# A change to a kernel

A Trainium2 kernel in raw Bass. Each change is traced through the code before it is run; then its result is given, and at the end why.

## The inputs

From the reference program:

~~~python
D_MODEL = 1024
BATCH = 1
SEQ = 256
DEPTH = 2
BRANCH_WIDTH = 512
N_BRANCHES = 3
SWA_Q_HEADS = 8
SWA_KV_HEADS = 2
SWA_GROUP = SWA_Q_HEADS // SWA_KV_HEADS
SWA_HEAD_DIM = BRANCH_WIDTH // SWA_Q_HEADS
WINDOW = 128
N_BUCKETS = 32
MAX_DISTANCE = 128
CONV_CHANNELS = BRANCH_WIDTH
CONV_WIDTH = 31
MLA_HEADS = 8
MLA_Q_RANK = 256
MLA_KV_RANK = 128
MLA_NOPE_DIM = 64
MLA_ROPE_DIM = 32
MLA_V_DIM = BRANCH_WIDTH // MLA_HEADS
ROPE_THETA = 10000.0
Q_BLOCK = 128
D_FF = 4 * D_MODEL
EPS = 1e-6
NEG_INF = -1e30
IN_SPLIT_SIZES = (
    SWA_Q_HEADS * SWA_HEAD_DIM,
    SWA_KV_HEADS * SWA_HEAD_DIM,
    SWA_KV_HEADS * SWA_HEAD_DIM,
    2 * CONV_CHANNELS,
    MLA_Q_RANK,
    MLA_KV_RANK,
    MLA_ROPE_DIM,
    N_BRANCHES * D_MODEL,
)
IN_COLS = sum(IN_SPLIT_SIZES)
IN_SPLIT_POINTS = tuple(sum(IN_SPLIT_SIZES[: i + 1]) for i in range(len(IN_SPLIT_SIZES) - 1))
DEPTH_2 = 1
GRID_W = 64
CTX_LEN = 256
H_RET = 4
RET_DK = 128
RET_DV = 128
RET_W = H_RET * RET_DV
def setup_inputs(seed=0):
    out = dict(first_inputs(seed))
    for name, value in second_inputs(seed + 1).items():
        if name != "x":
            out[name + "_2"] = value
    return out
def setup_inputs(seed=0):
    import zlib
    import numpy as np
    out = dict(_drawn_inputs(seed))
    spreads = {}
    factors = {'swa_sinks': 5.902,
     'g_q_norm': 4.025,
     'g_kv_norm': 3.303,
     'b_conv_ln': 3.579,
     'norm_mix_post_2': 4.203,
     'norm_ffn_post_2': 6.246,
     'gdn_a_log_2': 2.812,
     'ret_gn_w_2': 4.008,
     'gdn_norm_w_2': 4.677}
    for name, (base, spread) in spreads.items():
        noise = np.random.default_rng([zlib.crc32(name.encode()), seed]).standard_normal(out[name].shape)
        drawn = base * np.exp(spread * noise) if base else spread * noise
        out[name] = jnp.asarray(drawn.astype(out[name].dtype))
    for name, factor in factors.items():
        out[name] = (out[name] * factor).astype(out[name].dtype)
    return out
~~~

## The kernel

This version passes the check below. Parts that the changes do not touch are left out, as marked.

~~~python
from contextlib import ExitStack
import numpy as np
import concourse.bass as bass
import concourse.mybir as mybir
ALU = mybir.AluOpType
ACT = mybir.ActivationFunctionType
AX = mybir.AxisListType
F32 = mybir.dt.float32
I32 = mybir.dt.int32
F32R = mybir.dt.float32r
P = 128
D = 1024
T = 256
KT = D // P
LAYERS = 2
# ... lines 16 to 19 left out
N_BUCKETS = 32
FF_TILES = 32
SEG = ((0, 128), (128, 384))
CHUNK = 4096
SLOTS = 4
MOD_CHUNKS = 12
LAYER_CHUNKS = 32
# ... lines 27 to 29 left out
EXPERTS = 64
# ... lines 31 to 60 left out
ORDER_OF_UNITS = unit_order()
# ... lines 62 to 83 left out
LP_COLS = _at
# ... lines 85 to 149 left out
def at(l, per_layer, n):
    return l * per_layer + n
def build(nc, stream, experts, params_once, params_layer, consts, positions, ctx_t, x_t, small, wt_rows, out):
    with ExitStack() as ctx:
        def sb(name, shape, dt=F32):
            return ctx.enter_context(nc.sbuf_tensor(name, shape, dt))
        def sem(name):
            return ctx.enter_context(nc.semaphore(name))
        ps = ctx.enter_context(nc.psum_tensor("ps", [P, 8, 512], F32))
# ... lines 159 to 163 left out
        xT = sb("xT", [P, KT, T])
# ... lines 165 to 167 left out
        lay_all = sb("lay_all", [P, LAYERS, LP_COLS])
        ones = sb("ones", [P, P])
        modT = sb("modT", [P, 48, 2])
        def carve(at_, *dims):
            n = int(np.prod(dims))
            v = arena[:, at_:at_ + n]
            if len(dims) == 1:
                return v
            names = "abc"[:len(dims)]
            return v.rearrange(f"p ({' '.join(names)}) -> p {' '.join(names)}", **dict(zip(names, dims)))
# ... lines 178 to 197 left out
        sq_in = carve(26112, KT, T)
        ARENA_AT = SLOTS * CHUNK
        slot_raw = [placed(f"slot_{n}", CHUNK * n, [CHUNK], F32) for n in range(SLOTS)]
# ... lines 201 to 203 left out
        hm_lo = placed("h_mlp_rest", ARENA_AT + 23552, [KT, T])
        ff_hi = placed("ff_rounded", ARENA_AT, [FF_TILES, T])
# ... lines 206 to 211 stand in the diff
        bias = sb("bias", [P, HEADS, 384])
        rope_at = -(-nc.sbuf_base // 32) * 32
# ... lines 214 to 223 left out
        esum = sb("esum", [P, 3, 4])
# ... lines 225 to 235 left out
        def V_(name, k):
            return vec[:, VP[name] + k:VP[name] + k + 1]
# ... lines 238 to 243 stand in the diff
        free = [sem(f"bank_free_{b}") for b in range(2)]
        v_chain = sem("vector_step")
        a_chain = sem("scalar_step")
        s_ones = sem("ones_set")
# ... lines 248 to 251 left out
        s_x = sem("x_loaded")
        s_reach = sem("bias_masks_ready")
        s_bf = sem("bias_tiles_full")
        s_bc = sem("bias_tiles_copied")
# ... lines 256 to 261 stand in the diff
        s_cn = sem("latents_normed")
# ... lines 263 to 309 left out
        def wait_chunk(pe, l, c):
            pe.wait_ge(landed[c % SLOTS], at(l, 16 * LAYER_CHUNKS // SLOTS, 16 * (c // SLOTS + 1)))
        NCHUNK = MOD_CHUNKS + LAYERS * LAYER_CHUNKS + MIX_CHUNKS
        LAYER_AT = MOD_CHUNKS
        MIX_AT = MOD_CHUNKS + LAYERS * LAYER_CHUNKS
        MOD_FIRST = 4
        RK, RV, GK, GV, RQ, GQ, MIX_REST = (MIX_AT + c for c in range(7))
        ORDER = [LAYER_AT + c for c in range(LAYERS * LAYER_CHUNKS)]
        ORDER += [c for c in range(MOD_FIRST)] + [RK, 4, RQ, GK, 5, GQ, 6, GV, 7, RV, 8, 9, 10, 11]
        ORDER += [c for c in range(MIX_REST, NCHUNK)]
        assert sorted(ORDER) == list(range(NCHUNK))
# ... lines 321 to 340 left out
        def store_bias(sp):
            sp.wait_ge(s_bc, 6)
            rows = bias_rows.rearrange("(q g) h k -> q (g h) k", g=QG)
            for j in range(QG):
                for i in range(6):
                    src = bias_tile(i)[N_BUCKETS * j:N_BUCKETS * (j + 1), :]
                    if i < 2:
                        q0 = 4 * (QG * i + j)
                        dst = rows[q0:q0 + 4, :, 0:128].rearrange("q g k -> g q k")
                        sp.dma_start(dst, src.rearrange("p (q k) -> p q k", q=4)).then_inc(s_bs, 16)
                    else:
                        q0 = 2 * (QG * (i - 2) + j)
                        dst = rows[q0:q0 + 2, :, 128:384].rearrange("q g k -> g q k")
                        sp.dma_start(dst, src.rearrange("p (q k) -> p q k", q=2)).then_inc(s_bs, 16)
        def load_bias(sp):
            sp.wait_ge(s_bs, 16 * 6 * QG)
            sp.dma_start(bias[:, :, :], bias_rows).then_inc(s_bl, 16)
# ... lines 358 to 372 left out
        ctxT = bias[:, :, :].rearrange("p h k -> p (h k)")[:, 0:KT * T].rearrange("p (k t) -> p k t", k=KT)
        sq_x = carve(23552, KT, T)
# ... lines 375 to 380 stand in the diff
        buf = [[carve(12036 + 3072 * d + 512 * n, RH, C) for n in range(6)] for d in range(2)]
# ... lines 382 to 441 left out
        part = [work[0:EXPERTS, 620 + n:621 + n] for n in range(4)]
# ... lines 443 to 480 left out
        STEPS = [(q, s) for q in range(2) for s in range(2)]
# ... lines 482 to 488 stand in the diff
        F2 += ["gcol", "rkv100", "rkv101", "oret2", "oret3"]
        for q, s in STEPS:
            for d in range(2):
                F2 += [f"Gr{q}{s}{d}"]
            for d in range(2):
                F2 += [f"KK{q}{s}{d}", f"Br{q}{s}{d}"]
            if q:
                F2 += [f"KQ{q}{s}{d}" for d in range(2)]
            i = STEPS.index((q, s))
            F2 += [f"early{3 * i}"] if i else ["early0", "early1"]
            for n in range(4):
                F2 += [f"U{n}_{q}{s}{d}" for d in range(2)]
                if n == 0:
                    F2 += [f"early{3 * i + 1}"] if i else []
                    continue
                F2 += [f"W{w}{n}_{q}{s}{d}" for w in range(2) for d in range(2)]
                for d in range(2):
                    F2 += ([f"XU{n}_{q}{s}{d}"] if n < 3 else []) + [f"UX{n}_{q}{s}{d}"]
            F2 += [f"w{q}{s}{d}" for d in range(2)] + [f"v{q}{s}{d}" for d in range(2)]
            if q:
                F2 += [f"Gq{q}{s}{d}" for d in range(2)] + [f"o{q}{s}{d}" for d in range(2)]
            F2 += [f"S{q}{s}{d}" for d in range(2)] + [f"early{3 * i + 2}"]
        F2 += [f"ga{i}" for i in range(2, 6)] + ["ryT0", "ryT1", "gyT0", "gyT1", "ga6", "ga7"]
        F2 += [f"wr{i}" for i in range(4)] + [f"wg{i}" for i in range(4)] + [f"wo{i}" for i in range(4)] + ["mnorm", "fnorm"]
        F2_AT = {name: n for n, name in enumerate(F2)}
        assert len(F2_AT) == len(F2)
# ... lines 515 to 521 stand in the diff
            "combined", "h2_rounded", "silu_done", "gathered_copied", "hidden_copied", "y_by_scalar",
            "h2_rest", "routing", "expert_hidden_ready", "picks_ready", "gives_ready", "y_by_vector",
            "scalar_step_2", "loads2",
# ... lines 525 to 540 left out
        def in_wait(pe, n, c):
            if ENTRIES[n][1] == "main":
                main_wait(pe, n, c)
            elif c == 0:
# ... lines 545 to 560 left out
        def main_free(eng, n, c):
# ... lines 562 to 568 left out
            elif used_by == 1 or m == 0:
# ... lines 570 to 572 left out
        def E_(name):
            return events[name]
        def b2(name):
            return F2_AT[name] % 8
        def bank2(name, *dims):
            v = ps[:, b2(name), :]
            return v if not dims else v.rearrange("p (a b) -> p a b", a=dims[0])
        def room(pe, name):
            if F2_AT[name] >= 8:
                pe.wait_ge(free2[b2(name)], F2_AT[name] // 8)
        def got(eng, name):
            eng.wait_ge(full2[b2(name)], F2_AT[name] // 8 + 1)
        def read(eng, name):
            eng.sem_inc(free2[b2(name)], 1)
# ... lines 587 to 592 left out
        def second_tensor(pe):
            pend = [SLOTS - 1]
            chunk_at = [LAYERS * LAYER_CHUNKS]
            ones_m = ones[:, :]
            def mul(o, lhs, rhs, start, stop, **kw):
                mm = nc.tensor.matmul(o, lhs, rhs, start=start, stop=stop, **kw)
                if pend and start and not stop:
                    mm.then_inc(used[pend.pop()], 1)
                return mm
            def take():
                c = chunk_at[0]
                chunk_at[0] += 1
                pe.wait_ge(landed[c % SLOTS], 16 * (c // SLOTS + 1))
                return slot_raw[c % SLOTS][:, :]
# ... lines 607 to 609 left out
            def done(mm, name):
                mm.then_inc(full2[b2(name)], 1)
            def stats(name, src, nk, n, o=0):
                room(pe, name)
# ... lines 614 to 625 stand in the diff
                for k in range(KT):
                    j = k % 4
                    mm = mul(bank2(f"m{i}", 4)[32 * j:32 * j + 32], csil_w[:, k, :], w[:, k], k < 4, k >= 4)
                done(mm, f"m{i}")
                spent()
            def turn_mod(name, first):
                room(pe, name)
                for i in range(first, first + 4):
                    pe.wait_ge(E_("mod_rows"), i + 1)
                    for f in range(4):
                        o = 2 * (4 * (i - first) + f)
# ... lines 637 to 650 stand in the diff
                    room(pe, f"{nm}{t}")
                    if nm == "rk" and t == 2:
                        pe.wait_ge(E_("normed"), 2)
                    for k in range(KT):
                        if nm == "rk" and t == 0 and k % 2 == 0:
                            pe.wait_ge(E_("modulated"), k // 2 + 1)
                        mm = mul(bank2(f"{nm}{t}"), hT[:, k, t * P:(t + 1) * P], w[:, k * 512:(k + 1) * 512], k == 0, k == KT - 1)
                    done(mm, f"{nm}{t}")
            def conv_features(nm):
                w = take()
                for h in range(4):
                    room(pe, f"{nm}{h}")
                    for k in range(KT):
                        mm = mul(bank2(f"{nm}{h}"), w[:, (h * KT + k) * P:(h * KT + k + 1) * P], hT[:, k, :], k == 0, k == KT - 1)
                    done(mm, f"{nm}{h}")
                spent()
            def features(names, w, rhs, nk, o=0):
                for i, name in enumerate(names):
                    room(pe, name)
                    for j in range(2):
                        for k in range(nk):
                            a = o + ((2 * i + j) * nk + k) * P
                            mm = mul(bank2(name, 2)[:, j, :], w[:, a:a + P], rhs(k), k == 0, k == nk - 1)
                    done(mm, name)
            def unit_sums(names, src, first):
                for i, name in enumerate(names):
                    pe.wait_ge(E_("unit_squares"), first + i)
                    room(pe, name)
                    done(nc.tensor.matmul(bank2(name), ones_m, src[:, i, :, :].rearrange("p h d -> p (h d)"), start=True, stop=True), name)
            def turned(name, src):
                room(pe, name)
                for h in range(4):
                    mm = nc.tensor.transpose(bank2(name)[:, h * P:(h + 1) * P], src(h), T_("ident", P))
# ... lines 684 to 693 left out
            token_tiles("rk", take(), range(4))
            spent()
            mod_chunk(4)
# ... lines 697 to 699 left out
            mod_chunk(5)
            features(["gqA", "gqB"], take(), xh, KT)
            spent()
            mod_chunk(6)
            conv_features("gv")
            mod_chunk(7)
            room(pe, "gab")
            for t in range(4):
                for k in range(KT):
                    mm = mul(bank2("gab")[:, 16 * t:16 * t + 16], hT[:, k, t * P:(t + 1) * P], w_small[:, 16 * k:16 * k + 16], k == 0, k == KT - 1)
# ... lines 710 to 718 left out
            pe.wait_ge(E_("heads_ready"), 1)
# ... lines 720 to 724 left out
            pe.wait_ge(E_("heads_ready"), 2)
# ... lines 726 to 877 left out
            def squares_part(first):
                def part(k):
                    pe.wait_ge(E_("squares"), first + k // 2)
                    return sq_post[:, k, :]
# ... lines 882 to 887 left out
            for b in range(8):
                pe.wait_ge(free2[b], (len(F2) - b + 7) // 8)
# ... lines 890 to 892 left out
        def experts_tensor(pe):
            mm = nc.tensor.matmul
            ones_m = ones[:, :]
# ... lines 896 to 905 left out
            for t in range(2):
                for k in range(KT):
                    pe.wait_ge(E_("modulated"), 5 + k // 2)
# ... lines 909 to 983 left out
            def rows_of(i, j):
                _, _, first, width = unit_parts(ORDER_OF_UNITS[i])[j]
# ... lines 986 to 1053 left out
        def mod_row(i):
            if i < MOD_FIRST:
                return carve(24364 + 512 * i, 512)
            return (bflat[:, 2048:2560], bflat[:, 2560:3072], rope_cs[:, :, :].rearrange("p a t -> p (a t)"), T_("causal", 512))[i % 4]
        def second_scalar(act):
            link = Step(act, E_("scalar_step_2"))
            A = nc.scalar.activation
# ... lines 1061 to 1067 stand in the diff
            def copy_mod(i):
                got(act, f"m{i}")
                if i >= 2 * MOD_FIRST:
                    act.wait_ge(E_("mod_turned"), i - MOD_FIRST + 1)
# ... lines 1072 to 1086 stand in the diff
            act.wait_ge(E_("normed"), 1)
            for k in range(KT):
                z = A(hT[:, k, 0:T], hT[:, k, 0:T], ACT.Identity, bias=modT[:, k, 1:2], scale=gmix[:, 0, k:k + 1])
                if k % 2:
                    z.then_inc(E_("modulated"), 1)
            act.wait_ge(E_("loads2"), 48)
# ... lines 1093 to 1097 left out
            for t in range(4):
                got(act, f"rk{t}")
                link(A(kr[:, t, :, :].rearrange("p h d -> p (h d)"), bank2(f"rk{t}"), ACT.Copy, scale=float(C ** -0.5)))
                read(act, f"rk{t}")
            act.sem_inc(E_("copied"), 1)
            copy_mod(4)
            for t in (2, 3):
                got(act, f"rq{t}")
                link(nc.scalar.copy(qr[:, t - 2, :, :].rearrange("p h d -> p (h d)"), bank2(f"rq{t}")))
                read(act, f"rq{t}")
# ... lines 1108 to 1112 left out
            def conv_read(name, n):
                act.wait_ge(E_("conv_inputs"), n)
                read(act, name)
# ... lines 1116 to 1118 left out
            copy_mod(5)
# ... lines 1120 to 1122 left out
            copy_mod(6)
            for h in range(4):
                act.wait_ge(E_("convs"), h + 1)
                link(A(gkT[:, h, :], gkT[:, h, :], ACT.Silu))
                A(gkt[:, h, :, :].rearrange("p h d -> p (h d)"), gkT[:, h, :], ACT.Square).then_inc(E_("unit_squares"), 1)
# ... lines 1128 to 1130 left out
            for i in range(2):
                act.wait_ge(E_("convs"), 2 * i + 6)
                link(A(gqT[:, 2 * i:2 * i + 2, :], gqT[:, 2 * i:2 * i + 2, :], ACT.Silu))
                A(gvt[:, i, :, :].rearrange("p (a h) d -> p a (h d)", a=2), gqT[:, 2 * i:2 * i + 2, :], ACT.Square).then_inc(E_("unit_squares"), 1)
            copy_mod(7)
            got(act, "gab")
            link(nc.scalar.copy(ab, ps[:, b2("gab"), 0:64].rearrange("p (t c) -> p t c", t=4)))
            read(act, "gab")
            act.sem_inc(E_("copied"), 1)
            def copy_values(t):
                got(act, f"rv{t}")
                link(nc.scalar.copy(vr[:, t, :, :].rearrange("p h d -> p (h d)"), bank2(f"rv{t}")))
                read(act, f"rv{t}")
# ... lines 1144 to 1264 left out
            for i in range(4):
                got(act, f"wo{i}")
                A(sq_post[:, 2 * i:2 * i + 2, :], bank2(f"wo{i}", 2), ACT.Square, scale=0.5).then_inc(E_("squares"), 1)
            act.wait_ge(E_("mean_squares"), 12)
            A(stat3[:, 0:T], stat3[:, 0:T], ACT.Sqrt).then_inc(E_("roots"), 1)
            for i in range(4):
                act.wait_ge(E_("x_steps"), i + 5)
                A(sq_post[:, 2 * i:2 * i + 2, :], xT[:, 2 * i:2 * i + 2, :], ACT.Square).then_inc(E_("squares"), 1)
            act.wait_ge(E_("mean_squares"), 13)
            A(stat3[:, T:2 * T], stat3[:, T:2 * T], ACT.Sqrt).then_inc(E_("roots"), 1)
            for i in range(4):
# ... lines 1276 to 1278 left out
                z.then_inc(E_("modulated"), 1)
            experts_scalar(act, link)
        def experts_scalar(act, link):
# ... lines 1282 to 1317 left out
            A(token_of[:, 6:7], ones[:, 0:1], ACT.Sqrt)
            act.wait_ge(E_("combined"), UNITS)
            for t in range(2):
                for half in range(2):
                    z = A(xg[1].rearrange("p k s -> p (k s)")[:, 1024 * t + 512 * half:1024 * t + 512 * half + 512], ps[:, 4 + 2 * t + half, :], ACT.Square,
                          accum_out=y_sum[:, 2 * t + half:2 * t + half + 1])
            z.then_inc(E_("squares"), 1)
# ... lines 1325 to 1327 left out
            for half in range(2):
                A(y_norm[:, 0, 512 * half:512 * half + 512], ps[:, 4 + half, :], ACT.Identity, scale=y_scale[:, 0:1]).then_inc(E_("y_by_scalar"), 1)
# ... lines 1330 to 1332 left out
        def sync_tail(sp):
            for s in range(SLOTS):
                sp.wait_ge(used[s], NCHUNK // SLOTS + 1)
            def load(row, n, c):
                at_ = main_at_ring(n, c)
                place = main_place[at_][:, :]
                if c == 2:
                    return sp.dma_start(place, row[:, CHUNK:]).then_inc(main_landed[at_], 16)
                half = row[:, 0:CHUNK].rearrange("p (m h n) -> p h m n", m=4, h=2)[:, c]
                return sp.dma_start(place.rearrange("p (m n) -> p m n", m=4), half).then_inc(main_landed[at_], 16)
            for c in range(3):
                load(experts[EXPERTS], 0, c)
            sp.wait_ge(E_("routing"), 4)
            for n, c in PIECES[3:]:
                r = ENTRIES[n][2]
                e = sp.value_load(rank_expert[0:1, r:r + 1], min_val=0, max_val=EXPERTS - 1)
                main_free(sp, n, c)
                load(experts[bass.ds(e, 1), :, :].rearrange("a p n -> (a p) n"), n, c)
            for half in range(2):
                sp.wait_ge(E_("x_out"), half + 1)
                sp.dma_start(out[:, 4 * half:4 * half + 4, :], xT[:, 4 * half:4 * half + 4, :]).then_inc(s_out, 16)
            sp.wait_ge(s_out, 32)
# ... lines 1355 to 1373 left out
        def second_vector(dve):
            link = Step(dve, E_("vector_step_2"))
            tt, ts, stt = nc.vector.tensor_tensor, nc.vector.tensor_scalar, nc.vector.scalar_tensor_tensor
# ... lines 1377 to 1382 stand in the diff
            nc.vector.reciprocal(stat2[:, 0:T], stat2[:, 0:T]).then_inc(E_("mean_squares"), 1)
            dve.wait_ge(E_("roots"), 1)
            for k in range(KT):
# ... lines 1386 to 1391 stand in the diff
                for n in range(2):
                    z = tt(modT[:, first:last, n], bank2(name)[:, 0:2 * (last - first)].rearrange("p (f n) -> p f n", n=2)[:, :, n],
                           b_mod[:, first:last], ALU.add)
                link(z)
                read(dve, name)
                for n in scales:
                    link(ts(modT[:, 8 * n:8 * n + 8, :], modT[:, 8 * n:8 * n + 8, :], 1.0, None, ALU.add))
            for name, o, n in (("cnorm", T, 2), ("xnorm", 0, 3)):
# ... lines 1400 to 1402 left out
                read(dve, name)
                nc.vector.reciprocal(st, st).then_inc(E_("mean_squares"), 1)
                dve.wait_ge(E_("roots"), n)
                dve.wait_ge(E_("loads2"), 16) if o else dve.wait_ge(E_("x_steps"), 4)
                link(tt(hT[:, :, T - o:2 * T - o], ctxT if o else xT[:, :, :], heads_row(st, KT), ALU.mult))
            add_mod("mt0", 0, 4 * MOD_FIRST, (1,))
# ... lines 1409 to 1421 left out
            def conv3(dst, src, tap):
                w = [vec[:, cw + 3 * tap + i:cw + 3 * tap + i + 1] for i in range(3)]
                link(ts(dst, src(0), w[0], None, ALU.mult))
                link(stt(dst, src(1), w[1], dst, ALU.mult, ALU.add))
                link(stt(dst, src(2), w[2], dst, ALU.mult, ALU.add))
                dve.sem_inc(E_("convs"), 1)
            dve.wait_ge(E_("loads2"), 48)
# ... lines 1429 to 1441 left out
            dve.sem_inc(E_("heads_ready"), 1)
# ... lines 1443 to 1488 left out
            dve.sem_inc(E_("heads_ready"), 1)
# ... lines 1490 to 1705 left out
            for i in range(4):
                got(dve, f"wo{i}")
                dve.wait_ge(E_("squares"), i + 10)
# ... lines 1709 to 1717 left out
            for i in range(4):
                pair2 = slice(2 * i, 2 * i + 2)
                link(tt(mo[:, pair2, :], mo[:, pair2, :], heads_row(stat3[:, 0:T], 2), ALU.mult))
                tt(xT[:, pair2, :], xT[:, pair2, :], mo[:, pair2, :], ALU.add).then_inc(E_("x_steps"), 1)
# ... lines 1722 to 1726 left out
            for i in range(4):
                pair2 = slice(2 * i, 2 * i + 2)
                tt(h2T[:, pair2, :], xT[:, pair2, :], heads_row(stat3[:, T:2 * T], 2), ALU.mult).then_inc(E_("normed"), 1)
# ... lines 1730 to 1795 left out
            def hidden(dst, src, bank, weight, n):
                dve.wait_ge(E_("silu_done"), n)
                if weight is None:
                    tt(dst, src, ps[:, bank, 256:512], ALU.mult).then_inc(E_("expert_hidden_ready"), 1)
                else:
                    stt(dst, src, weight, ps[:, bank, 256:512], ALU.mult, ALU.mult).then_inc(E_("expert_hidden_ready"), 1)
# ... lines 1802 to 1865 left out
            for first in (LIGHT_SLOT, SPARE_SLOT):
                for j in range(2):
                    at_ = first + 64 * j
# ... lines 1869 to 1893 left out
            dve.wait_ge(E_("squares"), 18)
# ... lines 1895 to 1901 left out
            for k in range(KT):
                dve.wait_ge(E_("turned"), 4 + k // 2 + 1)
                z = stt(xT[:, k, :], ps[:, k // 2, (k % 2) * T:(k % 2) * T + T], gpost2[:, k:k + 1], xT[:, k, :], ALU.mult, ALU.add)
                if k % 4 == 3:
                    z.then_inc(E_("x_out"), 1)
# ... lines 1907 to 1918 stand in the diff
                    store_bias(sp)
                    load_bias(sp)
            sync_tail(sp)
# ... lines 1922 to 1925 left out
        def _(pe):
            ones_m = ones[:, :]
# ... lines 1928 to 1930 left out
            def mul(o, lhs, rhs, start, stop):
                mm = nc.tensor.matmul(o, lhs, rhs, start=start, stop=stop)
                if pending and start and not stop:
                    mm.then_inc(used[pending.pop()], 1)
                return mm
# ... lines 1936 to 1938 left out
            pe.wait_ge(s_ones, 1)
            for l in range(LAYERS):
                def tiles(name, chunk, offset, lhs_cols, rhs, nk, half, rows=slice(0, P)):
                    for k in range(nk):
                        o = offset + k * lhs_cols
                        mm = mul(pair(name)[rows, half, :], slot_raw[chunk % SLOTS][:, o:o + lhs_cols], rhs(k), k == 0, k == nk - 1)
                    return mm
                def done(mm, name, chunk=None):
# ... lines 1947 to 1968 stand in the diff
                wait_chunk(pe, l, 1)
                wait_free(pe, "kv", l)
                tiles("kv", 1, 0, P, h, KT, 0)
                for t in range(2):
                    for k in range(KT):
                        mm = nc.tensor.matmul(pair("kv")[:, 1, t * P:(t + 1) * P], hx[:, k, t * P:(t + 1) * P],
                                              slot_raw[1][:, 1024 + k * P:1024 + (k + 1) * P], start=(k == 0), stop=(k == KT - 1))
# ... lines 1976 to 1986 left out
                for i in range(4):
                    if i == 2:
                        pe.wait_ge(s_cq, at(l, 3, 2))
                        wait_free(pe, "c_norm", l)
                        for k in range(2):
                            nc.tensor.matmul(pair("c_norm")[:, 0, :], ones_m, csq[:, k, :], start=(k == 0), stop=(k == 1))
                        done(nc.tensor.matmul(pair("c_norm")[:, 1, :], ones_m, csq[:, 2, :], start=True, stop=True), "c_norm")
# ... lines 1994 to 2012 left out
                for t in range(2):
                    wait_free(pe, f"vup{t}", l)
                    done(nc.tensor.matmul(ps[:, bank_of(f"vup{t}"), :], ckvT[:, 0, t * P:(t + 1) * P],
                                          slot_raw[2][:, 3328:3840], start=True, stop=True), f"vup{t}")
# ... lines 2017 to 2083 left out
                def conv_mean():
                    pe.wait_ge(s_cv, at(l, 1, 1))
                    wait_free(pe, "conv_mean", l)
                    for k in range(4):
                        mm = mul(pair("conv_mean")[:, 0, :], ones_m, conv[:, k, :], k == 0, k == 3)
                    done(mm, "conv_mean")
                def conv_var():
                    pe.wait_ge(s_cc, at(l, 1, 1))
                    wait_free(pe, "conv_var", l)
                    for k in range(4):
                        mm = mul(pair("conv_var")[:, 0, :], ones_m, upad[:, k, 0:T], k == 0, k == 3)
# ... lines 2095 to 2124 left out
                def three(o, n, k, lo, x_hi, x_lo, start, stop, first):
                    pe.wait_ge(s_wl, at(l, 32, n + 1))
                    hi = w_hi[:, n % 3, k * P:(k + 1) * P]
                    if first:
                        mul(o, hi, x_hi, start, False)
# ... lines 2130 to 2132 left out
                    if first and n:
                        mm.then_inc(s_wu, 1)
                    return nc.tensor.matmul(o, lo, x_hi, start=False, stop=stop)
                for i in range(16):
# ... lines 2137 to 2145 left out
                            mm = three(pair(f"up{i}")[:, j, :], i, j * KT + k, slot_lo[c % SLOTS][:, o:o + P], hm_hi[:, k, :], hm_lo[:, k, :],
                                       k == 0, k == KT - 1, j == 0 and k == 0)
# ... lines 2148 to 2157 stand in the diff
                    for j in range(2):
                        c = 24 + 2 * i + j
# ... lines 2160 to 2169 left out
        def gate_conv(act, l):
            act.wait_ge(s_cv, at(l, 1, 1))
            act.wait_ge(s_cl, at(l, 2, 1))
            nc.scalar.activation(upad[:, :, 0:T], conv[:, :, :], ACT.Square).then_inc(s_cc, 1)
# ... lines 2174 to 2180 left out
        @block.scalar
        def _(act):
# ... lines 2183 to 2201 stand in the diff
                nc.scalar.copy(kv[:, :, :], pair("kv")).then_inc(free[bank_of("kv")], 1)
                wait_read(act, "kv", l)
# ... lines 2204 to 2206 left out
                nc.scalar.activation(csq[:, 0:2, :], pair("cq"), ACT.Square).then_inc(s_cq, 1)
                nc.scalar.copy(cqT[:, :, :], pair("cq")).then_inc(free[bank_of("cq")], 1)
                wait_full(act, "ckv", l)
                nc.scalar.activation(csq[:, 2, :], pair("ckv")[:, 0, :], ACT.Square).then_inc(s_cq, 1)
# ... lines 2211 to 2256 left out
                def exps(n):
                    act.wait_ge(s_nm, at(l, 16, n + 1))
                    for t, (a, e) in enumerate(SEG):
                        mm = nc.scalar.activation(probs[:, n % 3, a:e], probs[:, n % 3, a:e], ACT.Exp,
                                                  bias=nmax[:, n % 3, t:t + 1], accum_out=esum[:, n % 3, t:t + 1])
# ... lines 2262 to 2286 left out
                def round_half(n):
# ... lines 2288 to 2291 left out
                    nc.scalar.copy(w_hi[:, n % 3, :], slot_raw[c % SLOTS][:, (n % 2) * 2048:(n % 2) * 2048 + 2048]).then_inc(s_wh, 1)
# ... lines 2293 to 2295 left out
                for i in range(4):
                    wait_read(act, f"out{i}", l)
                    for k in (2 * i, 2 * i + 1):
                        z = nc.scalar.activation(hm_hi[:, k, :], xT[:, k, :], ACT.Identity, scale=L_(l, "g_mlp", k))
                    z.then_inc(s_hh, 1)
                nc.scalar.activation(sq_mlp[:, :, :], xT[:, :, :], ACT.Square).then_inc(s_sq, 1)
                if l == LAYERS - 1:
                    act.dma_start(ctxT, ctx_t).then_inc(E_("loads2"), 16)
                for i in range(16):
# ... lines 2305 to 2309 left out
                    nc.scalar.activation(ff_hi[:, 2 * i:2 * i + 2, :], relu[:, i % 2, :].rearrange("p (h t) -> p h t", h=2), ACT.Square).then_inc(s_hh, 1)
# ... lines 2311 to 2316 stand in the diff
        def _(dve):
            link = Step(dve, v_chain)
            tt, ts, stt = nc.vector.tensor_tensor, nc.vector.tensor_scalar, nc.vector.scalar_tensor_tensor
            nc.vector.memset(ones[:, :], 1.0)
            for k in range(4):
                z = nc.vector.memset(upad[:, k, 0:CONV_W - 1], 0.0)
# ... lines 2323 to 2329 stand in the diff
                nc.vector.tensor_reduce(lane[:, :], id4.rearrange("p (g b) -> p b g", g=QG), AX.X, ALU.add)
# ... lines 2331 to 2380 left out
            for l in range(LAYERS):
                ts(half_w[:, :], lay_all[:, l, LP["w_dw"]:LP["w_dw"] + 4 * CONV_W], 0.5, None, ALU.mult)
                def over_tokens(n):
                    return stat[:, 0, :].rearrange("p (o t) -> p o t", o=1).broadcast_to([P, n, T])
                def mean_square(n):
                    dve.wait_ge(s_st, at(l, 2, n))
                    link(ts(stat[:, 0, :], ps[:, SUM_BANK, 0:T], 1.0 / D, EPS, ALU.mult, ALU.add))
# ... lines 2388 to 2393 stand in the diff
                q_scaled(0)
                for k in (0, 4):
                    z = tt(hx[:, k:k + 4, :], x_gained(l)[:, k:k + 4, :], over_tokens(4), ALU.mult)
# ... lines 2397 to 2402 stand in the diff
                nc.vector.memset(upad[:, :, 0:CONV_W - 1], 0.0)
# ... lines 2404 to 2526 left out
                def rest_half(n):
# ... lines 2528 to 2530 left out
                    tt(slot_lo[c % SLOTS][:, o], slot_raw[c % SLOTS][:, o], w_hi[:, n % 3, :].bitcast(F32), ALU.subtract).then_inc(s_wl, 1)
                for i in range(4):
                    wait_full(dve, f"out{i}", l)
                    xs = xT[:, 2 * i:2 * i + 2, :]
# ... lines 2535 to 2539 left out
                    for k in (2 * i, 2 * i + 1):
                        z = stt(hm_lo[:, k, :], xT[:, k, :], L_(l, "g_mlp", k), hm_hi[:, k, :].bitcast(F32), ALU.mult, ALU.subtract)
                    z.then_inc(s_h, 1)
                for i in range(16):
                    dve.wait_ge(s_hh, at(l, 20, 4 + i + 1))
                    r = relu[:, i % 2, :].rearrange("p (h t) -> p h t", h=2)
# ... lines 2546 to 2557 stand in the diff
                        xs = xT[:, 2 * i:2 * i + 2, :]
# ... lines 2559 to 2580 left out
def _features(w, first, count, width=P):
    return [_tiles(w, np.arange(first + i * width, first + (i + 1) * width)) for i in range(count)]
# ... lines 2583 to 2600 left out
    S = 2064
# ... lines 2602 to 2612 left out
def arrays_of(i):
    a = {k: np.asarray(v) for k, v in i.items()}
    stream = [_chunks(_features(a["w_mod_2"][0], 0, 48))]
    for l in range(LAYERS):
# ... lines 2617 to 2619 left out
    stream = np.concatenate(stream)
# ... lines 2621 to 2666 left out
~~~

## The check

Each version is built for the chip and then run in the instruction-level simulator with its race detector on. The run must end, and the outputs must be finite and agree with the reference within bounds. A version can fail by a data race, a semaphore race, a deadlock, NaN or inf, wrong values, a read of memory that it has not written, or a refusal by the build. The simulator fills memory that was never written with NaN and refuses most reads of bytes that still belong to an earlier tile.

## Change 1, to the kernel above

~~~diff
--- before.py
+++ after.py
@@ -206,6 +206,7 @@
         ff_lo = placed("ff_rest", ARENA_AT + 8192, [FF_TILES, T])
         sq_mlp = carve(14336, KT, T)
         SUM_BANK = 6
+        ctx_sq = carve(26112, KT, T)
         def x_gained(l):
             return carve(23552 if l else 6144, KT, T)
         bias_at = -(-nc.sbuf_base // 32) * 32
@@ -238,6 +239,9 @@
         def L_(l, name, k):
             return lay_all[:, l, LP[name] + k:LP[name] + k + 1]
         s_load = sem("inputs_loaded")
+        s_lay = sem("layer_params_loaded")
+        s_first = sem("first_half_chunk_landed")
+        s_x2 = sem("x_second_half_loaded")
         landed = [sem(f"chunk_landed_{s}") for s in range(SLOTS)]
         used = [sem(f"chunk_used_{s}") for s in range(SLOTS)]
         full = [sem(f"bank_full_{b}") for b in range(2)]
@@ -256,6 +260,7 @@
         s_bs = sem("bias_rows_stored")
         s_bl = sem("bias_landed")
         s_sq = sem("squares_ready")
+        s_ss = sem("squares_summed")
         s_var = sem("variance_ready")
         s_std = sem("deviation_ready")
         s_h = sem("h_ready")
@@ -375,6 +380,7 @@
         sq2 = carve(12036, KT, 2 * T)
         bflat = bias[:, :, :].rearrange("p h k -> p (h k)")
         kr = bflat[:, 0:2048].rearrange("p (t h d) -> p t h d", t=4, h=RH)
+        ctx_sums = bflat[:, 2048:3072].rearrange("p (k t) -> p k t", k=4)
         o_ret = bflat[:, 2048:3072].rearrange("p (t h d) -> p t h d", t=2, h=RH)
         o_gdn = qr
         stat2 = carve(11012, 2 * T)
@@ -482,7 +488,7 @@
         def tile_of(q, s, d):
             return 2 * q + (s if d == 0 else 1 - s)
         RET_STEPS = [(q, s, d) for q, s in STEPS[:3] for d in range(2)]
-        F2 = ["fin", "cnorm", "m0", "m1", "xnorm"] + [f"m{i}" for i in range(2, MOD_FIRST)] + ["mt0"] + [f"rk{t}" for t in range(4)]
+        F2 = ["m0", "cnorm", "fin"] + [f"m{i}" for i in range(1, MOD_FIRST)] + ["xnorm", "mt0"] + [f"rk{t}" for t in range(4)]
         F2 += ["m4", "rq2", "rq3"] + [f"gk{h}" for h in range(4)] + ["m5", "gqA", "gqB", "m6"] + [f"gv{h}" for h in range(4)] + ["m7", "gab"]
         F2 += [f"l2k{h}" for h in range(4)] + ["rv0", "rv1", "l2qA", "l2qB", "rv2", "rv3", "mt1", "m8", "krT2", "krT3", "qrT2", "qrT3", "m9"]
         F2 += [f"gkt{t}" for t in range(4)] + ["m10", "rkv000", "rkv001", "gvt0", "gvt1", "m11", "rkv010", "rkv011", "gvt2", "gvt3", "mt2"]
@@ -515,7 +521,7 @@
         full2 = [sem(f"result_full_{b}") for b in range(8)]
         free2 = [sem(f"result_free_{b}") for b in range(8)]
         events = {name: sem(name) for name in (
-            "squares", "modulated", "unit_squares", "heads_ready",
+            "squares", "pairs_summed", "modulated", "unit_squares", "heads_ready",
             "decay_ready", "ret_keys_scaled", "ret_scores", "ret_scores_decayed",
             "spread", "level_mask", "inverse", "u_copied", "rhs", "w_copied", "spread_q", "vnew", "queries", "tail", "heads_normed", "branch_inputs", "merged2",
             "tables_full", "turned", "gathered", "gate_up_half", "gate_up_done", "hidden_turned", "down_done",
@@ -614,12 +620,6 @@
                 for k in range(nk):
                     mm = mul(bank2(name)[:, o:o + n], ones_m, src(k), k == 0, k == nk - 1)
                 done(mm, name)
-            def x_squares(src, first):
-                def part(k):
-                    pe.wait_ge(E_("squares"), first + k // 2)
-                    return src[:, k, :]
-                return part
-            stats("fin", x_squares(sq_x, 1), KT, T)
             def mod_chunk(i):
                 w = take().rearrange("p (f k n) -> p k f n", f=4, k=KT)
                 room(pe, f"m{i}")
@@ -637,14 +637,16 @@
                         mm = nc.tensor.matmul(bank2(name)[:, o:o + 2], mod_row(i)[:, f * P:(f + 1) * P], lane[:, 0:2], start=True, stop=True)
                     mm.then_inc(E_("mod_turned"), 1)
                 done(nc.tensor.matmul(bank2(name)[:, 64:66], mod_row(first + 3)[:, 0:P], lane[:, 0:2], start=True, stop=True), name)
-            pe.wait_ge(E_("squares"), 5)
-            stats("cnorm", lambda k: sq2[:, k, T:2 * T], KT, T)
             pe.wait_ge(s_csil, 1)
             mod_chunk(0)
-            mod_chunk(1)
-            stats("xnorm", x_squares(sq2[:, :, 0:T], 6), KT, T)
-            for i in range(2, MOD_FIRST):
+            pe.wait_ge(E_("pairs_summed"), 1)
+            stats("cnorm", lambda k: ctx_sums[:, k, :], 2, T)
+            pe.wait_ge(E_("pairs_summed"), 2)
+            stats("fin", lambda k: sq_x[:, k, :], 2, T)
+            for i in range(1, MOD_FIRST):
                 mod_chunk(i)
+            pe.wait_ge(E_("pairs_summed"), 3)
+            stats("xnorm", lambda k: sq2[:, k, 0:T], 2, T)
             turn_mod("mt0", 0)
             def token_tiles(nm, w, tiles):
                 for t in tiles:
@@ -1061,7 +1063,6 @@
             for i in range(4):
                 act.wait_ge(s_end, 4 * (LAYERS - 1) + i + 1)
                 A(sq_x[:, 2 * i:2 * i + 2, :], xT[:, 2 * i:2 * i + 2, :], ACT.Square).then_inc(E_("squares"), 1)
-            act.wait_ge(E_("loads2"), 16)
             act.wait_ge(s_end, 4 * LAYERS)
             act.dma_start(c2, consts[:, CP_FIRST:]).then_inc(E_("loads2"), 16)
             act.dma_start(w_small, small).then_inc(E_("loads2"), 16)
@@ -1072,15 +1073,16 @@
                 nc.scalar.copy(mod_row(i), bank2(f"m{i}")).then_inc(E_("mod_rows"), 1)
                 act.wait_ge(E_("mod_rows"), i + 1)
                 read(act, f"m{i}")
-            A(sq2[:, :, T:2 * T], ctxT, ACT.Square).then_inc(E_("squares"), 1)
             act.wait_ge(E_("mean_squares"), 1)
             A(stat2[:, 0:T], stat2[:, 0:T], ACT.Sqrt).then_inc(E_("roots"), 1)
+            copy_mod(0)
             for i in range(4):
                 act.wait_ge(E_("x_steps"), i + 1)
                 A(sq2[:, 2 * i:2 * i + 2, 0:T], xT[:, 2 * i:2 * i + 2, :], ACT.Square).then_inc(E_("squares"), 1)
+            copy_mod(1)
             act.wait_ge(E_("mean_squares"), 2)
             A(stat2[:, T:2 * T], stat2[:, T:2 * T], ACT.Sqrt).then_inc(E_("roots"), 1)
-            for i in range(MOD_FIRST):
+            for i in range(2, MOD_FIRST):
                 copy_mod(i)
             act.wait_ge(E_("mean_squares"), 3)
             A(stat2[:, 0:T], stat2[:, 0:T], ACT.Sqrt).then_inc(E_("roots"), 1)
@@ -1377,6 +1379,12 @@
             cp, red = nc.vector.tensor_copy, nc.vector.tensor_reduce
             def inv(a, src, n):
                 link(ts(a, src, 1.0 / n, EPS, ALU.mult, ALU.add))
+            def sum_pairs(sq, first):
+                for i in range(1, 4):
+                    dve.wait_ge(E_("squares"), first + i)
+                    link(tt(sq[:, 0:2, :], sq[:, 0:2, :], sq[:, 2 * i:2 * i + 2, :], ALU.add))
+                dve.sem_inc(E_("pairs_summed"), 1)
+            sum_pairs(sq_x, 2)
             got(dve, "fin")
             inv(stat2[:, 0:T], bank2("fin")[:, 0:T], D)
             read(dve, "fin")
@@ -1386,6 +1394,7 @@
                 z = stt(xT[:, k, :], xT[:, k, :], V_("g_final", k), stat2[:, 0:T], ALU.mult, ALU.mult)
                 if k % 2:
                     z.then_inc(E_("x_steps"), 1)
+            sum_pairs(sq2[:, :, 0:T], 6)
             b_mod = vec[:, VP["b_mod"]:VP["b_mod"] + 48]
             def add_mod(name, first, last, scales):
                 got(dve, name)
@@ -1907,12 +1916,17 @@
         block = ctx.enter_context(nc.Block())
         @block.sync
         def _(sp):
-            sp.dma_start(xT[:, :, :], x_t).then_inc(s_x, 16)
+            sp.dma_start(lay_all[:, :, :], params_layer).then_inc(s_lay, 16)
+            for n in range(2):
+                sp.dma_start(xT[:, 4 * n:4 * n + 4, :], x_t[:, 4 * n:4 * n + 4, :]).then_inc((s_x, s_x2)[n], 16)
+            sp.dma_start(slot_raw[0][:, 0:2048], stream[ORDER[0], :, 0:2048]).then_inc(s_first, 16)
+            sp.dma_start(slot_raw[0][:, 2048:], stream[ORDER[0], :, 2048:]).then_inc(landed[0], 16)
             sp.dma_start(pos_i[:, :], positions).then_inc(s_load, 16)
             sp.dma_start(cst[:, :], consts[:, 0:CP_FIRST]).then_inc(s_load, 16)
             sp.dma_start(vec[:, :], params_once).then_inc(s_load, 16)
-            sp.dma_start(lay_all[:, :, :], params_layer).then_inc(s_load, 16)
             for i, chunk in enumerate(ORDER):
+                if i == 0:
+                    continue
                 sp.wait_ge(used[i % SLOTS], i // SLOTS + 1)
                 sp.dma_start(slot_raw[i % SLOTS][:, :], stream[chunk]).then_inc(landed[i % SLOTS], 16)
                 if i == 5:
@@ -1947,22 +1961,23 @@
                     mm.then_inc(full[bank_of(name)], 1)
                 h = lambda k: hx[:, k, :]
                 def sums_in():
-                    for k in range(KT):
-                        pe.wait_ge(s_sq, at(l, 9, 2 * (k // 2) + 2))
-                        mm = mul(ps[:, SUM_BANK, 0:T], ones_m, sq_in[:, k, :], k == 0, k == KT - 1)
+                    pe.wait_ge(s_ss, at(l, 2, 1))
+                    for k in range(2):
+                        mm = mul(ps[:, SUM_BANK, 0:T], ones_m, sq_in[:, k, :], k == 0, k == 1)
                     mm.then_inc(s_st, 1)
                 def gained(k):
-                    pe.wait_ge(s_sq, at(l, 9, 2 * (k // 2) + 1))
+                    pe.wait_ge(s_sq, at(l, 9, k // 2 + 1))
                     return x_gained(l)[:, k, :]
-                if l == 0:
-                    sums_in()
-                wait_chunk(pe, l, 0)
                 for i in range(2):
+                    if l == 0 and i == 0:
+                        pe.wait_ge(s_first, 16)
+                    else:
+                        wait_chunk(pe, l, 0)
                     wait_free(pe, f"q{i}", l)
                     for j in range(2):
                         mm = tiles(f"q{i}", 0, (2 * i + j) * 1024, P, gained, KT, j)
                     done(mm, f"q{i}")
-                    if l and i == 0:
+                    if i == 0:
                         sums_in()
                 spent(0)
                 pe.wait_ge(s_h, at(l, 5, 1))
@@ -2148,10 +2163,10 @@
                     done(mm, f"up{i}")
                     if i % 2 == 1:
                         spent(c)
-                    if i == 1:
-                        pe.wait_ge(s_sq, at(l, 9, 9))
-                        for k in range(KT):
-                            mm = mul(ps[:, SUM_BANK, 0:T], ones_m, sq_mlp[:, k, :], k == 0, k == KT - 1)
+                    if i == 3:
+                        pe.wait_ge(s_ss, at(l, 2, 2))
+                        for k in range(2):
+                            mm = mul(ps[:, SUM_BANK, 0:T], ones_m, sq_mlp[:, k, :], k == 0, k == 1)
                         mm.then_inc(s_st, 1)
                 for i in range(4):
                     wait_free(pe, f"down{i}", l)
@@ -2183,19 +2198,23 @@
             link = Step(act, a_chain)
             for l in range(LAYERS):
                 if l == 0:
-                    act.wait_ge(s_x, 16)
-                    act.wait_ge(s_load, 16 * 4)
+                    act.wait_ge(s_ones, 1)
+                    nc.scalar.activation(esum[:, 0, 0:1], ones[:, 0:1], ACT.Identity)
+                    act.wait_ge(s_lay, 16)
                 for i in range(4):
                     if l:
                         act.wait_ge(s_end, 4 * (l - 1) + i + 1)
+                    elif i % 2 == 0:
+                        act.wait_ge((s_x, s_x2)[i // 2], 16)
                     for k in (2 * i, 2 * i + 1):
                         z = nc.scalar.activation(x_gained(l)[:, k, :], xT[:, k, :], ACT.Identity, scale=L_(l, "g_mix", k))
                     z.then_inc(s_sq, 1)
+                for i in range(4):
                     nc.scalar.activation(sq_in[:, 2 * i:2 * i + 2, :], xT[:, 2 * i:2 * i + 2, :], ACT.Square).then_inc(s_sq, 1)
                 act.wait_ge(s_var, at(l, 3, 1))
                 nc.scalar.activation(stat[:, 0, :], stat[:, 0, :], ACT.Sqrt).then_inc(s_std, 1)
                 if l == 0:
-                    act.wait_ge(s_load, 16 * 4)
+                    act.wait_ge(s_load, 16 * 3)
                     nc.scalar.activation(csil[:, :, 0], vec[:, VP["c"]:VP["c"] + 8], ACT.Exp, scale=-1.0)
                     nc.scalar.activation(csil[:, :, 1], vec[:, VP["c_ctx"]:VP["c_ctx"] + 8], ACT.Exp, scale=-1.0).then_inc(s_sil, 1)
                 wait_full(act, "kv", l)
@@ -2311,6 +2330,9 @@
                     round_half(i + 3)
                 for n in range(19, 32):
                     round_half(n)
+                    if l == LAYERS - 1 and n == 21:
+                        act.wait_ge(E_("loads2"), 16)
+                        nc.scalar.activation(ctx_sq[:, :, :], ctxT, ACT.Square).then_inc(E_("squares"), 1)
                 link.restart()
             second_scalar(act)
         @block.vector
@@ -2323,7 +2345,7 @@
             link(z)
             dve.sem_inc(s_ones, 1)
             nc.vector.memset(csil_w[:, :, :], 0.0)
-            dve.wait_ge(s_load, 16 * 4)
+            dve.wait_ge(s_lay, 16)
             def bias_masks():
                 link(nc.vector.tensor_copy(pos_f[:, :], pos_i[:, 0:T]))
                 id4 = T_("ident", P)
@@ -2388,6 +2410,10 @@
                 def q_scaled(i):
                     wait_full(dve, f"q{i}", l)
                     tt(qT[:, 2 * i:2 * i + 2, :], pair(f"q{i}"), over_tokens(2), ALU.mult).then_inc(free[bank_of(f"q{i}")], 1)
+                for i in range(1, 4):
+                    dve.wait_ge(s_sq, at(l, 9, 4 + i + 1))
+                    z = link(tt(sq_in[:, 0:2, :], sq_in[:, 0:2, :], sq_in[:, 2 * i:2 * i + 2, :], ALU.add))
+                dve.sem_inc(s_ss, 1)
                 mean_square(1)
                 nc.vector.reciprocal(stat[:, 0, :], stat[:, 0, :]).then_inc(s_var, 1)
                 dve.wait_ge(s_std, at(l, 3, 1))
@@ -2397,6 +2423,7 @@
                 z.then_inc(s_h, 1)
                 q_scaled(1)
                 if l == 0:
+                    dve.wait_ge(s_load, 16 * 3)
                     bias_masks()
                     silu_of_c()
                     angles()
@@ -2546,12 +2573,22 @@
                     link(tt(r, r, r, ALU.mult))
                     tt(ff_lo[:, 2 * i:2 * i + 2, :], r, ff_hi[:, 2 * i:2 * i + 2, :].bitcast(F32), ALU.subtract).then_inc(s_hd, 1)
                     rest_half(i + 3)
-                    if i == 3:
+                    if i == 1:
+                        dve.wait_ge(s_sq, at(l, 9, 9))
+                        for n in (4, 2):
+                            link(tt(sq_mlp[:, 0:n, :], sq_mlp[:, 0:n, :], sq_mlp[:, n:2 * n, :], ALU.add))
+                        dve.sem_inc(s_ss, 1)
+                    if i == 5:
                         mean_square(2)
                         link(nc.vector.reciprocal(stat[:, 0, :], stat[:, 0, :]))
                 for n in range(19, 34):
                     if n < 32:
                         rest_half(n)
+                    if l == LAYERS - 1 and n == 23:
+                        dve.wait_ge(E_("squares"), 1)
+                        link(tt(ctx_sums, ctx_sq[:, 0:4, :], ctx_sq[:, 4:8, :], ALU.add))
+                        link(tt(ctx_sums[:, 0:2, :], ctx_sums[:, 0:2, :], ctx_sums[:, 2:4, :], ALU.add))
+                        dve.sem_inc(E_("pairs_summed"), 1)
                     i = (n - 21) // 4
                     if n in (21, 25, 29, 33):
                         wait_full(dve, f"down{i}", l)
~~~

### Trace

1. Hunks in order.
 - `ctx_sq = carve(26112, KT, T)`: a new name on the bytes of `sq_in`.
 - New semaphores `s_lay`, `s_first`, `s_x2`, `s_ss` and event `pairs_summed`.
 - `ctx_sums`: `bflat` columns 2048 to 3071.
 - `F2`: the first eight names become m0, cnorm, fin, m1, m2, m3, xnorm, mt0 (banks 0 to 7).
 - Second-part PE: squares are pre-added on Vector, so `stats` runs with nk=2 and m0 goes first.
 - Second-part Scalar: the context square moves out and `copy_mod(0)` and `copy_mod(1)` move up.
 - Second-part Vector: `sum_pairs` is added.
 - SP: split loads. First-part PE: `sums_in` uses 2 matmuls and the MLP sum moves from i==1 to i==3.
 - Scalar: per-half x waits, a warm-up activation, context square at n==21.
 - Vector: additions on `sq_in` and `sq_mlp`, context sums at n==23, later `s_load` wait.

2. Loads. Does each reader wait for its own half? `xT` tiles 0–3 raise `s_x` and tiles 4–7 raise `s_x2`. Scalar waits `(s_x, s_x2)[i // 2]` at i=0 and i=2, before tiles 0 and 4. For chunk 0, q0 reads columns (0+j)*1024, up to 2047, after `s_first` 16. q1 reads 2048 to 4095 after `wait_chunk(pe, l, 0)`, where landed[0] >= 16 comes from the second half alone. Each semaphore here has one DMA in flight, as the Trainium skill's DMA page asks. The skipped `used[0]` wait is for trip 0; the initial increment is in lines left out. Slot 0 shows no earlier user in the printed lines.

3. `s_load` now totals 48. Scalar waits 48 before `vec`, and Vector waits 48 before `bias_masks`. Earlier Vector work reads `lay_all`, after `s_lay`, and Scalar's `L_` scale also follows `s_lay`. No printed line still asks for 64. The warm-up reads `ones` after `s_ones` and writes `esum[:, 0, 0:1]`, later rewritten by `exps`, behind Scalar's own `link` waits.

4. `s_sq` counts per layer: gained tiles 1–4, squares 5–8, MLP 9. `gained(k)` waits k//2+1, thus 1 to 4. Vector waits 4+i+1 = 6, 7, 8; value 6 covers pairs 0 and 1. After 8 it may also read `x_gained` for `hx`. Each add is linked before `dve.sem_inc(s_ss, 1)`, so the increment follows completion. PE waits 2l+1, adds tiles 0 and 1, and raises `s_st`. Is there a cycle? q0 needs gained tiles, weights and its bank; `sums_in` follows q0; `mean_square(1)` follows that; `q_scaled(0)` comes next. It is acyclic.

5. MLP sum. Vector at i==1 folds 8 tiles to 4, then to 2, and raises `s_ss` to 2l+2. PE needs it after up3. Vector's i==1 needs `s_hh` for up1 and `rest_half(4)`, whose rounding needs half 1 finished, which PE signals in up2. PE passes up2 and up3 before blocking, so nothing circles. `mean_square(2)` is at i==5, after PE's i==3. `sq_mlp` (14336–16383) meets `ff_lo` tiles 24 and up, written at i=12, after `s_st` has been awaited. `mul(..., k == 0, k == 1)` still has a start without stop, so a pending `used` increment pops.

6. `ctx_sq` 26112–28159 at n==21 of layer 1. Does anything live there? Three `w_hi` buffers make `round_half(21)` need half 18 released (its wait is left out), and that half belongs to down0. The ups are then finished, and all of `ff` was ready by half 17. Before the change, at layer 1's start, `sq_in` occupied these bytes during layer 0's downs, so their use is established. Scalar waits loads2 >= 16 before reading `ctxT`. `mod_row(3)`, 25900–26411, overlaps `ctx_sq`; its copy follows m3, which PE issues after `pairs_summed` 1, after Vector's read.

7. `ctx_sums` fills `bflat` up to 3072 = 8*384 and does not touch `ctxT` (0–2047). Vector waits squares >= 1. `mod_row(4)` reuses 2048–2559 only after m4, later on PE than cnorm. Vector at n==23 waits for Scalar's n==21, which waits on DMAs and for half 18's release; no cycle. Scalar passes loads2 >= 16 before issuing the two other loads, so no mixed increments can meet that wait.

8. `squares` now runs: context 1, x 2–5, normalised x 6–9. `sum_pairs(sq_x, 2)` waits 3, 4, 5; `sum_pairs(sq2..., 6)` waits 7, 8, 9. The total before later users stays 9, so the later wait for 10 holds. `mean_squares` and `roots` keep the order fin, cnorm, xnorm.

9. `copy_mod(0)` writes 24364–24875, inside `sq_x` (23552–25599). Scalar runs it after mean_squares 1, which follows fin, which follows `pairs_summed` 2. Vector's reads of tiles 3–5 and PE's reads of tiles 0–1 are past. Tails: PE m1 to m3 need chunks only. Chunk 67 needs used[3], popped by m0's first matmul; chunk 68 needs used[0], popped by cnorm's k=0. Scalar's `copy_mod(1)` before mean_squares 2 waits for m1, which needs nothing from that root.

10. Bank reuse: rk0 waits for m0's read, rk1 cnorm, rk2 fin, rk3 m1, m4 m2, rq2 m3, rq3 xnorm, gk0 mt0. Each gets one read, so counts agree.

11. First use of banks 0 and 1. `room` does not wait for an index below 8, and `full` and `free` show two banks for the pair names, downs included. m0 (bank 0) waits only for its chunk and `s_csil`. cnorm (bank 1) waits for `pairs_summed` 1, raised at n==23, while down3 is read at n==33. Formerly cnorm waited squares >= 5, after all `s_end`. Is there still an order? down2 is read at n=29, before `rest_half(30)`, which PE needs for down3, so down2's bank is ordered. For down3's bank the order must come from a wait at the end of the down loop, lines 2160–2169, left out. In the passing code fin entered bank 0 after squares 1 only; that is ordered either by such a wait or by down3 lying in bank 1. In the second case cnorm's write would be unordered with Vector's read of down3, and the PSUM page makes that a collision hazard. In time, m0's eight 512-column fp32 matmuls separate them widely.

12. Operands: the added tensor_tensor calls are SBUF to SBUF, start at partition 0 and have equal shapes; in-place outputs coincide exactly with in0. The sums are the same mathematics reassociated, so values hold.

13. Weighing. Every count and alias traced closes. The riskiest access is cnorm's write to bank 1 beside down3's read; the line that would close it is not printed. A data race there is the main alternative. The forecast is a pass with that reservation.

Verdict before the run: it passes the check (chance of passing: 66 in 100).

### Result

The version failed with a data race.

~~~text
PsumBankConflict: PSUM bank conflict (core 0): DVE READ(ps) and the earlier PE WRITE(ps) both use PSUM bank 1, partitions 0-31, and nothing orders them: the earlier instruction is PE instruction #4444 and engine DVE is only synchronized with PE instructions through #4434.
Prior Instruction I-9776 :  PE Matmult out=[dt.float32@ps_set+512:[[4096, 128], [1, 256]]] in=[dt.float32@bias_set+2304:[[3072, 128], [1, 256]], dt.float32@ones_set:[[128, 128], [1, 128]]] start_tensor_calc=False stop_tensor_calc=True tile_size=(128, 128) tile_position=(0, 0)  update:S[result_full_1]++1
Current Instruction I-18624 : DVE TensorTensor wait:S[bank_full_1]>=68 out=[dt.float32@relu_49_set+512:[[1024, 128], [1, 512]]] in=[dt.float32@ps_set+512:[[4096, 128], [1, 512]], dt.float32@mem_set+41984:[[44544, 128], [0, 2], [1, 256]]] op=AluOpType.mult  update:S[bank_free_1]++1
~~~

## Trying a fix

Step 11 found this: PE Matmult #4444 is `cnorm` (`result_full_1`), and the DVE read with `bank_full_1` is that of `down3`, both in bank 1. `cnorm` needs the last `s_end` before it; that wait leaves `m0` and the early context sum where the change put them.

~~~diff
--- before.py
+++ after.py
@@ -640,4 +640,5 @@
             pe.wait_ge(s_csil, 1)
             mod_chunk(0)
+            pe.wait_ge(s_end, 4 * LAYERS)
             pe.wait_ge(E_("pairs_summed"), 1)
             stats("cnorm", lambda k: ctx_sums[:, k, :], 2, T)
~~~

Scalar already waits for `s_end` at `4 * LAYERS`, likely raised by Vector after it has consumed `down3`, so bank 1 is read before `cnorm` writes. Vector needs only matmuls that PE issued before this wait, so no cycle forms, and no count changes. `m0` in bank 0 stays ordered through the halves that `down3` needs. The remaining risk is a second fault hidden in the reused arena or in lines left out. Chance of passing: 86 in 100.

The patched version passed the check.

The pass confirms that the last `s_end` puts `down3`'s read before `cnorm`'s write, a point the forecast marked likely because the line that raises `s_end` is left out; the patched version was not run on a chip. The patch cures the fault. It gives up the overlap of `cnorm` with the end of the down loop, where `pairs_summed` 1 alone admitted it. `cnorm` may still run before `pairs_summed` 2.

## Why change 1 failed

The deciding rule is the check's: a PE write and a DVE read of one PSUM bank and quadrant need an order between them. PE's queue order puts `cnorm` after the down matmuls, but not after DVE's read of their result. `room` waits only when `F2_AT[name] >= 8`.

Before the change, `pe.wait_ge(E_("squares"), 5)` held `cnorm` behind Scalar's waits on every `s_end`; the change removed it.

The Trainium skill's PSUM page says that a simultaneous TensorE write and VectorE read of one bank and quadrant raises `PSUM_COLLISION` and mostly gives the reader wrong data. By the message `cnorm` also writes 256 columns that the read covers, so a write that came before the read would replace results not yet read. Whether either happens on a chip, with `m0` between them, was not run.

The trace in hindsight. Step 11 found the place, then did not follow it to the finding. It wrote that "the order must come from a wait at the end of the down loop" and that `m0`'s matmuls "separate them widely". The report shows that no such wait orders this read, and elapsed time orders nothing.

The printed code was enough to lean the other way. The new wait of `cnorm` is met at n == 23, and the read comes at n == 33. If `down3` lay in bank 1, `cnorm` entered it with no printed wait on that read; if it lay in bank 0, `m0` did.

The step named both explanations of the passing code but did not choose between them. `fin` entering bank 0 after squares 1 is explained by `down2` sitting there, read before `rest_half(30)`; so it was no evidence of an unseen wait. Step 13 then ranked the race below a pass. The patched version supplies a wait of the kind that was lost, on `s_end` itself.

To carry over. When a change moves a result earlier or replaces its wait, recheck the PSUM bank it enters: name the wait, or the chain of waits, that puts its first write after the previous tenant's last read, especially where the bank bookkeeping skips first uses.
